# A change to a kernel

A Trainium2 kernel in raw Bass. Each change is traced through the code before it is run; then its result is given, and at the end why.

## The inputs

From the reference program:

~~~python
D_MODEL = 1024
BATCH = 1
SEQ = 512
DEPTH = 2
GRID_W = 64
CTX_LEN = 256
N_EVEN = (DEPTH + 1) // 2
N_ODD = DEPTH // 2
RMS_EPS = 1e-6
POOL_WIDTH = D_MODEL // 2
POOL_WINDOWS = (2, 4, 8, 16)
POOL_GROUP = POOL_WIDTH // len(POOL_WINDOWS)
HG_WIDTH = D_MODEL // 2
HG_HEAD_DIM = 128
HG_HEADS = HG_WIDTH // HG_HEAD_DIM
HG_CHUNK = 64
AB_IN = POOL_WIDTH + 5 * HG_WIDTH
AB_MIX = POOL_WIDTH + HG_WIDTH
ATT_HEAD_DIM = 128
ATT_HEADS = D_MODEL // ATT_HEAD_DIM
ATT_KV_HEADS = 2
ATT_GROUP = ATT_HEADS // ATT_KV_HEADS
ATT_IN = (ATT_HEADS + 2 * ATT_KV_HEADS) * ATT_HEAD_DIM
Q_BLOCK = 128
ROPE_THETA = 10000.0
FFN_HIDDEN = ((8 * D_MODEL + 3 * 256 - 1) // (3 * 256)) * 256
F32 = jnp.float32
N_A_LAYERS = DEPTH // 2
N_B_LAYERS = DEPTH - N_A_LAYERS
GATED_NORM_EPS = 1e-5
SSM_EXPAND = 2
SSM_D_INNER = SSM_EXPAND * D_MODEL
SSM_HEAD_DIM = 64
SSM_N_HEADS = SSM_D_INNER // SSM_HEAD_DIM
SSM_N_GROUPS = 8
SSM_D_STATE = 128
SSM_CONV = 4
SSM_CHUNK = 128
FFN_DIM = 2816
def setup_inputs(seed=0):
    out = dict(first_inputs(seed))
    for name, value in second_inputs(seed + 1).items():
        if name != "x":
            out[name + "_2"] = value
    return out
def setup_inputs(seed=0):
    import zlib
    import numpy as np
    out = dict(_drawn_inputs(seed))
    spreads = {}
    factors = {'norm_g': 2.796,
     'hg_lower': 8.0,
     'hg_onorm_g': 8.0,
     'att_qnorm_g': 8.0,
     'att_knorm_g': 8.0,
     'a_norm_2': 4.427,
     'ssm_conv_b_2': 4.906,
     'ssm_d_2': 200.0,
     'ssm_norm_2': 6.759,
     'kv_norm_2': 8.0,
     'b_norm_2': 8.0,
     'ffn_norm_2': 6.104}
    for name, (base, spread) in spreads.items():
        noise = np.random.default_rng([zlib.crc32(name.encode()), seed]).standard_normal(out[name].shape)
        drawn = base * np.exp(spread * noise) if base else spread * noise
        out[name] = __import__('jax').numpy.asarray(drawn.astype(out[name].dtype))
    for name, factor in factors.items():
        out[name] = (out[name] * factor).astype(out[name].dtype)
    return out
~~~

## The kernel

This version passes the check below. Parts that the changes do not touch are left out, as marked.

~~~python
import numpy as np
import concourse.bass as bass
from concourse import mybir
from contextlib import ExitStack
P = 128
D = 1024
ND = D // P
TL, TC = 512, 256
TA = TL + TC
HID = 2816
NH = HID // P
EPS = 1e-6
# ... lines 13 to 16 left out
CH = 128
NCH = TA // CH
HEADS = 4
LEVELS = (1, 2, 4, 8, 16, 32, 64)
# ... lines 21 to 42 left out
def upto(taken, n, seed=0):
    return taken[0], taken[1] + n + seed
# ... lines 45 to 47 left out
    def take(self, name, n):
        if name not in self.sems:
            self.sems[name], self.at[name] = self.make(name), 0
        base = self.at[name]
        self.at[name] += n
        return self.sems[name], base
def build(nc, xT, ctxT, cvec, vecs, cst, ada0n, ada0, ada1, w_ab_in, w_ab_out, w_pool, w_f0u, w_f0d, w_att_in, w_att_out,
# ... lines 55 to 58 left out
    with ctx:
# ... lines 60 to 112 left out
        cnt = Counts(lambda n: ctx.enter_context(nc.semaphore(n)))
# ... lines 114 to 161 left out
        class Gemm(Phase):
# ... lines 163 to 220 left out
            def pe(self, pe):
# ... lines 222 to 241 left out
                def turn(i, a):
# ... lines 243 to 245 left out
                    for n in range(SPL if head else 0, self.per):
                        bank = self.bank(n)
                        pe.wait_ge(mm_free, self.tile0 + self.per * i + n + 1 + NBANK - self.per)
                        both = self.ctx_rhs is not None and self.per * a + n >= self.ctx_from
                        first_tile = self.early is not None and not head and isinstance(i, int) and i == 0 and n == 0
                        for part in range(self.parts):
# ... lines 252 to 255 left out
                            if both and self.gate_ctx:
                                pe.wait_ge(*self.gate_ctx)
                            for rhs, dst in ((self.rhs, ps[bank][:, 0:self.t]),) + (
                                    ((self.ctx_rhs, self.ctx_out(n)),) if both else ()):
# ... lines 260 to 681 left out
        class Residual(Phase):
# ... lines 683 to 686 left out
            def ready(self, k):
                return (self.added[0], self.added[1] + k + 1)
# ... lines 689 to 843 left out
        class LatChainSide(Side):
            def __init__(self, add_gain, tail, gain, shift):
# ... lines 846 to 848 left out
                self.norm, self.hi, self.lo = cnt.take("lc_norm", ND), cnt.take("lc_hi", ND), cnt.take("lc_lo", ND)
# ... lines 850 to 947 left out
        class Start(Phase):
            def __init__(self):
# ... lines 950 to 954 left out
                self.in_ps, self.copied, self.turned = cnt.take("st_rows", 4), cnt.take("st_copied", 4), cnt.take("st_turned", 1)
# ... lines 956 to 964 left out
            def pe(self, pe):
                pe.wait_ge(*upto(self.c_ready, 1))
                for k in range(ND):
                    pe.wait_ge(*upto(self.w_in[k], 16))
                    for q in range(4):
                        last = nc.tensor.matmul(ps[q][0:2, :], c_silu[:, k], ada_n[k][:, 512 * q:512 * q + 512], start=k == 0, stop=k == ND - 1)
                        if k == ND - 1:
                            last.then_inc(self.in_ps[0], 1)
# ... lines 973 to 983 left out
            def act(self, act):
# ... lines 985 to 997 left out
                for q in range(4):
                    act.wait_ge(*upto(self.in_ps, q + 1))
# ... lines 1000 to 1012 left out
        class AdaEnd(Phase):
            def __init__(self, layer, a, b, gates, gate):
                super().__init__()
                self.layer, self.a, self.b, self.gates, self.gate = layer, a, b, gates, gate
                self.ready = cnt.take("mods_ready", 1)
                self.done = upto(self.ready, 1)
            def dve(self, dve):
# ... lines 1020 to 1031 left out
                sig(nc.vector, last, self.ready)
        z = arena("z", [P, 24, TA], 48 * K)
        LAT, CTX = slice(TC, TA), slice(0, TC)
        lbv, omlv = small[:, 8:16], small[:, 16:24]
        f_ready = cnt.take("hg_f", 2 * HEADS)
        def z_evac_act(g, act, i, a):
            funcs = {0: [ACT.Copy] * 4, 1: [ACT.Silu] * 4}.get(a, [ACT.Silu, ACT.Sigmoid, ACT.Sigmoid, ACT.Copy])
            if a == 4:
                act.wait_ge(ada_used, 4 + 2 * 32)
            for n in range(4):
                act.wait_ge(chunk_done, g.tile(i, n))
                dst = z[:, 4 * i + n]
                nc.scalar.activation(dst[:, LAT], g.out(n), funcs[n])
                nc.scalar.activation(dst[:, CTX], g.ctx_out(n), funcs[n]).then_inc(mm_free, 1)
                if a >= 2 and n >= 2:
                    back, head = n - 2, a - 2
                    d = 4 * back + head
                    f = z[:, 9 + 4 * head + back]
                    act.wait_ge(mm_free, NBANK + g.tile0 + 4 * i + n)
                    nc.scalar.activation(f, f, ACT.Identity, scale=omlv[:, d:d + 1], bias=lbv[:, d:d + 1]).then_inc(f_ready[0], 1)
        PW = 8 + TC + 8 + TL + 8
        p_buf = [arena(f"p_buf{i}", [P, PW], 120 * K + 3200 * i) for i in range(3)]
        p_edge = at("p_edge", [P, 4, 32], made["ssd_mask"][0])
        hmask = arena("hmask", [P, 5, P], 129 * K + 512)
        class HgPrep(Phase):
            def __init__(self):
                super().__init__()
                self.val = loaded(2)
                self.diff, self.lb = cnt.take("lb_diff", 1), cnt.take("lb_ready", 1)
            def sp(self, sp):
                a, w = CST["pool_edge"]
                sp.dma_start(p_edge[:, :, :].rearrange("p g t -> p (g t)"), cst[:, a:a + w]).then_inc(phase_in, 16)
                a, w = CST["hg_mask"]
                sp.dma_start(hmask[:, :, :].rearrange("p l t -> p (l t)"), cst[:, a:a + w]).then_inc(phase_in, 16)
            def dve(self, dve):
                sig(nc.vector, nc.vector.tensor_tensor(small[:, 24:32], V("hg_lower", 0, 8), V("hg_lower", 8, 8), ALU.subtract), self.diff)
                dve.wait_ge(self.lb[0], self.lb[1] + 1)
                vstep(nc.vector.tensor_scalar(omlv, lbv, -1.0, 1.0, ALU.mult, ALU.add))
            def act(self, act):
                act.wait_ge(self.diff[0], self.diff[1] + 1)
                sig(nc.scalar, nc.scalar.activation(lbv, small[:, 24:32], ACT.Sigmoid), self.lb)
        class Windows:
            def __init__(self, edges):
                self.edges = edges
                self.ready = cnt.take("pool_y", 4)
            def dve(self, g, dve, turn):
                if turn == 0:
                    dve.wait_ge(phase_in, self.edges)
                    dve.wait_ge(mm_free, NBANK + g.tile0 + 4)
                    for i in range(3):
                        last = nc.vector.memset(p_buf[i][:], 0.0)
                    vstep(last)
                for w in (2 * turn, 2 * turn + 1):
                    u, half = z[:, w], 1 << w
                    nc.vector.tensor_copy(p_buf[2][:, 8:8 + TC], u[:, CTX])
                    vstep(nc.vector.tensor_copy(p_buf[2][:, 16 + TC:16 + TC + TL], u[:, LAT]))
                    src = 2
                    for j in range(w + 1):
                        step, dst = 1 << j, j % 2
                        n = PW - 2 * step + 1
                        vstep(nc.vector.tensor_tensor(p_buf[dst][:, 0:n], p_buf[src][:, 0:n], p_buf[src][:, step:step + n], ALU.add))
                        src = dst
                    s_ctx, s_lat = p_buf[src][:, 8 - half:8 - half + TC], p_buf[src][:, 16 + TC - half:16 + TC - half + TL]
                    for e, v in enumerate((s_ctx[:, 0:8], s_ctx[:, TC - 8:TC], s_lat[:, 0:8], s_lat[:, TL - 8:TL])):
                        last = nc.vector.tensor_tensor(v, v, p_edge[:, w, 8 * e:8 * e + 8], ALU.mult)
                    vstep(last)
                    nc.vector.scalar_tensor_tensor(u[:, CTX], s_ctx, 0.5 / half, u[:, CTX], ALU.mult, ALU.subtract)
                    sig(nc.vector, nc.vector.scalar_tensor_tensor(u[:, LAT], s_lat, 0.5 / half, u[:, LAT], ALU.mult, ALU.subtract), self.ready)
        hg_q = [[arena(f"hg_q{b}{d}", [P, TA], (6 * b + 3 * d) * K) for d in range(2)] for b in range(2)]
        hg_k = [[arena(f"hg_k{b}{d}", [P, TA], (12 + 6 * b + 3 * d) * K) for d in range(2)] for b in range(2)]
        hg_t = [arena(f"hg_t{d}", [P, TA], (24 + 3 * d) * K) for d in range(2)]
        hg_a = [arena(f"hg_a{b}", [P, NCH, P], (30 + 3 * b) * K) for b in range(2)]
        v_tok = [arena(f"v_tok{b}", [P, NCH, P], (36 + 3 * b) * K) for b in range(2)]
        k_tok = [arena(f"k_tok{d}", [P, NCH, P], (42 + 3 * d) * K) for d in range(2)]
        h_st = [[arena(f"h_st{d}{i}", [P, P], 120 * K + 512 * (5 * d + i)) for i in range(NCH - 1)] for d in range(2)]
        p_w = arena("p_w", [P, 4, P], 125 * K)
        t_end = lambda b, d: small[:, 32 + 12 * b + 6 * d:38 + 12 * b + 6 * d]
        mix_hi = [arena(f"mix_hi{k}", [P, TA], (48 + 3 * (k if k < 4 else 8 + 4 * (k - 4))) * K, f32r) for k in range(8)]
        mix_lo = [arena(f"mix_lo{k}", [P, TA], (48 + 3 * (4 + k if k < 3 else 10 if k == 3 else 9 + 4 * (k - 4))) * K, f32r) for k in range(8)]
        TAIL_POOL = {2: (0, 3), 3: (1,), 4: (2,)}
        class Hgrn(Phase):
            def __init__(self, gate, windows):
                super().__init__()
# ... lines 1115 to 1121 stand in the diff
                self.rstd, self.o_read, self.gated = cnt.take("hg_rstd", n), cnt.take("hg_o_read", n), cnt.take("hg_gated", n)
                self.mix_hi, self.mix_lo = cnt.take("hg_mix_hi", n), cnt.take("hg_mix_lo", n)
                self.pool_hi, self.pool_lo = cnt.take("pool_hi", 4), cnt.take("pool_lo", 4)
                self.in_ps = cnt.take("hg_in_ps", 15 * n)
                self.uses = []
                for h in range(n + 1):
                    t = h - 1
                    self.uses += [("diag", h), ("v", h), ("level", h, 0)] if h < n else []
                    self.uses += [("k", t, 0)] if t >= 0 else []
                    self.uses += [("level", h, 1)] if h < n else []
# ... lines 1132 to 1141 stand in the diff
                return two[(0, 1, 3)[self.uses.index(use) % 3]]
            def chunks(self, *use):
                return self.slot(*use)[:, 0:TA].rearrange("p (c t) -> p c t", c=NCH)
            def ready(self, *use):
                return upto(self.in_ps, self.uses.index(use) + 1)
            def freed(self, what, h, i=0):
                if what == "diag":
                    return upto(self.diag, h + 1)
                if what == "v":
                    return upto(self.v_read, h + 1)
                if what == "level":
                    return upto(self.masked, 5 * h + i + 1) if i < 5 else upto(self.blocks, 2 * h + i - 4)
                if what == "k":
                    return upto(self.k_read, 2 * h + i + 1)
                if what == "kv":
                    return upto(self.chained, h + 1)
                if what == "sum":
                    return upto(self.sum_read, h + 1)
                return upto(self.pool_lo, self.pool_at.index(h) + 1)
            def order(self, d):
                return [1, 0, 5, 4, 3, 2] if d else list(range(NCH))
            def sp(self, sp):
                sp.wait_ge(*upto(self.windows.ready, 4))
                sp.dma_start(p_w[:, :, :], w_pool).then_inc(phase_in, 16)
            def pe(self, pe):
                pe.wait_ge(*self.gate)
                def open_slot(*use):
                    at_ = self.uses.index(use)
                    if at_ >= 3:
                        pe.wait_ge(*self.freed(*self.uses[at_ - 3]))
                    return self.chunks(*use)
# ... lines 1173 to 1180 stand in the diff
                                last = nc.tensor.matmul(dst[:, c], k, q, start=True, stop=True)
                            else:
                                first = lambda a: a.rearrange("p (n s t) -> p n s t", s=2, t=half)[:, :, 0]
                                last = nc.tensor.matmul(first(dst[:, c]), k, first(q), start=True, stop=True)
                        last.then_inc(self.in_ps[0] if d else self.half_read[0], 1)
                def turned(dst, src, n):
                    for c in range(n):
                        last = nc.tensor.transpose(dst[:, c], src[:, c * CH:(c + 1) * CH], ident[:])
                    last.then_inc(self.in_ps[0], 1)
                def tail_k(t, d):
                    dst = open_slot("k", t, d)
                    pe.wait_ge(*upto(self.stepped, 14 * t + 13 + d))
                    for i, c in enumerate(self.order(d)[:-1]):
                        last = nc.tensor.transpose(dst[:, i], hg_k[t % 2][d][:, c * CH:(c + 1) * CH], ident[:])
                    last.then_inc(self.in_ps[0], 1)
                def tail_kv(t, d):
                    dst = open_slot("kv", t, d)
                    pe.wait_ge(*upto(self.k_read, 2 * t + d + 1))
                    for i, c in enumerate(self.order(d)[:-1]):
                        last = nc.tensor.matmul(dst[:, i], k_tok[d][:, i], v_tok[t % 2][:, c], start=True, stop=True)
                    last.then_inc(self.in_ps[0], 1)
                def tail_o(t):
                    if t >= 1:
                        pe.wait_ge(*upto(self.o_read, t))
                    pe.wait_ge(*upto(self.masked, 5 * t + 5))
                    pe.wait_ge(*upto(self.blocks, 2 * t + 2))
                    pe.wait_ge(*upto(self.chained, t + 1))
                    for c in range(NCH):
                        dst = two[2][:, c * CH:(c + 1) * CH]
                        states = [(d, self.order(d).index(c) - 1) for d in range(2) if self.order(d).index(c)]
                        nc.tensor.matmul(dst, v_tok[t % 2][:, c], hg_a[t % 2][:, c], start=True, stop=False)
                        for j, (d, i) in enumerate(states):
                            last = nc.tensor.matmul(dst, h_st[d][i][:], hg_q[t % 2][d][:, c * CH:(c + 1) * CH], start=False, stop=j == len(states) - 1)
                    last.then_inc(self.o_ready[0], 1)
                def tail_pool(g):
                    open_slot("pool", g)
                    dst = self.slot("pool", g)
                    pe.wait_ge(phase_in, self.val)
                    pe.wait_ge(*upto(self.windows.ready, 4))
                    nc.tensor.matmul(dst[:, 0:512], p_w[:, g], z[:, g, 0:512], start=True, stop=True)
                    nc.tensor.matmul(dst[:, 512:TA], p_w[:, g], z[:, g, 512:TA], start=True, stop=True).then_inc(self.in_ps[0], 1)
                def tail_sum(t):
                    open_slot("sum", t)
                    dst, sq = self.slot("sum", t), z[:, 10 + 4 * t]
                    pe.wait_ge(*upto(self.o_sq, t + 1))
                    nc.tensor.matmul(dst[:, 0:512], ones[:], sq[:, 0:512], start=True, stop=True)
                    nc.tensor.matmul(dst[:, 512:TA], ones[:], sq[:, 512:TA], start=True, stop=True).then_inc(self.in_ps[0], 1)
                for h in range(HEADS + 1):
                    t = h - 1
                    if h < HEADS:
                        q, v = z[:, 8 + 4 * h], z[:, 11 + 4 * h]
                        dst = open_slot("diag", h)
                        pe.wait_ge(*upto(self.k_ready, 2 * h + 2))
                        for c in range(NCH):
                            for d in range(2):
                                last = nc.tensor.matmul(dst[:, c], hg_k[h % 2][d][:, c * CH:(c + 1) * CH], q[:, c * CH:(c + 1) * CH], start=d == 0, stop=d == 1)
                        last.then_inc(self.in_ps[0], 1)
                        turned(open_slot("v", h), v, NCH)
                        level(h, 0)
                    if t >= 0:
                        tail_k(t, 0)
                    if h < HEADS:
                        level(h, 1)
                    if t >= 0:
                        tail_k(t, 1)
                    if h < HEADS:
                        level(h, 2)
                    if t >= 0:
                        tail_kv(t, 0)
# ... lines 1250 to 1265 stand in the diff
                def keys(h):
                    for d in range(2):
                        if h >= 2:
                            act.wait_ge(*upto(self.k_read, 2 * (h - 2) + 2))
                        act.wait_ge(*upto(f_ready, 2 * h + d + 1))
                        nc.scalar.activation(hg_k[h % 2][d][:], z[:, 9 + 4 * h + d], ACT.Identity, scale=-1.0, bias=ones[:, 0:1]).then_inc(self.k_ready[0], 1)
                def block(h, l):
                    half, src = LEVELS[l], self.chunks("level", h, l)
                    act.wait_ge(*self.ready("level", h, l))
                    act.wait_ge(*upto(self.masked, 5 * h + 5))
                    for n in range(CH // (2 * half)):
                        lo, hi = slice(2 * half * n, 2 * half * n + half), slice(2 * half * n + half, 2 * half * n + 2 * half)
# ... lines 1278 to 1283 stand in the diff
                for h in range(HEADS + 1):
                    t = h - 1
                    if h < HEADS:
                        act.wait_ge(*self.ready("v", h))
# ... lines 1288 to 1305 stand in the diff
                    if t >= 0:
                        act.wait_ge(*self.ready("sum", t))
# ... lines 1308 to 1314 stand in the diff
                        nc.scalar.copy(mix_hi[4 + t][:], z[:, 11 + 4 * t]).then_inc(self.mix_hi[0], 1)
            def dve(self, dve):
                def queries(h):
                    for d in range(2):
                        if h >= 2:
                            dve.wait_ge(*upto(self.o_ready, h - 1))
                        dve.wait_ge(*upto(f_ready, 2 * h + d + 1))
                        nc.vector.tensor_tensor(hg_q[h % 2][d][:], z[:, 8 + 4 * h], z[:, 9 + 4 * h + d], ALU.mult).then_inc(self.q_ready[0], 1)
                def step(h, l):
                    half, b = LEVELS[l], h % 2
                    n = TA // (2 * half)
                    for d in range(2):
                        t = self.prod(h, d, l)
                        nxt = t_end(b, d) if l == 6 else self.prod(h, d, l + 1, flat=True)
                        q, k = (x_[:, :].rearrange("p (n s t) -> p n s t", s=2, t=half) for x_ in (hg_q[b][d], hg_k[b][d]))
                        qs, ks = (0, 1) if d else (1, 0)
                        if l:
                            dve.wait_ge(*upto(self.stepped, 14 * h + 2 * l + d - 1))
                        else:
# ... lines 1334 to 1341 stand in the diff
                def mask(h, l):
                    dve.wait_ge(*self.ready("level", h, l))
                    dve.wait_ge(*(upto(self.masked, 5 * h + l) if l else upto(self.diag, h + 1)))
                    m = hmask[:, l:l + 1].bitcast(mybir.dt.uint32).to_broadcast([P, NCH, P])
                    nc.vector.copy_predicated(hg_a[h % 2][:, :, :], m, self.chunks("level", h, l)).then_inc(self.masked[0], 1)
                dve.wait_ge(*self.gate)
                queries(0)
                dve.wait_ge(phase_in, self.windows.edges)
                for h in range(HEADS + 1):
                    t = h - 1
                    if h < HEADS:
                        dve.wait_ge(*self.ready("diag", h))
                        nc.vector.tensor_tensor(hg_a[h % 2][:, :, :], self.chunks("diag", h), ident[:, :].unsqueeze(1).to_broadcast([P, NCH, P]),
                                                ALU.mult).then_inc(self.diag[0], 1)
                        for l in range(4):
                            step(h, l)
                            mask(h, l)
                    if t >= 0:
                        for d in range(2):
                            dve.wait_ge(*self.ready("kv", t, d))
                        if t >= 1:
                            dve.wait_ge(*upto(self.o_ready, t))
                        for i in range(NCH - 1):
                            for d in range(2):
                                kv = self.chunks("kv", t, d)[:, i]
                                c = self.order(d)[i]
                                if i:
                                    last = nc.vector.scalar_tensor_tensor(h_st[d][i][:], h_st[d][i - 1][:], t_end(t % 2, d)[:, c:c + 1], kv, ALU.mult, ALU.add)
                                else:
                                    last = nc.vector.tensor_copy(h_st[d][0][:], kv)
                            if i < NCH - 2:
                                vstep(last)
                        sig(nc.vector, last, self.chained)
# ... lines 1375 to 1380 stand in the diff
                                                       mix_hi[g][:].bitcast(f32), ALU.mult, ALU.subtract).then_inc(self.pool_lo[0], 1)
                    if t >= 0:
                        dve.wait_ge(*upto(self.rstd, t + 1))
# ... lines 1384 to 1391 stand in the diff
                        step(h, 6)
# ... lines 1393 to 1398 stand in the diff
                return v if flat else v.rearrange("p (n s) -> p n s", s=2)
        def y_evac(dst, cdst=None):
            def act(g, act, i, a):
                for n in range(g.per):
                    for j in range(n * g.parts, (n + 1) * g.parts) if g.hi_act else ():
                        g.after_chunk(act, i, j)
                    act.wait_ge(chunk_done, g.tile(i, n))
                    ins = nc.scalar.copy(dst[:, bass.ds(g.per * i + n, 1)].rearrange("p o t -> p (o t)"), g.out(n))
                    if cdst is not None:
                        ins = nc.scalar.copy(cdst[:, bass.ds(g.per * i + n, 1)].rearrange("p o t -> p (o t)"), g.ctx_out(n))
                    ins.then_inc(mm_free, 1)
            return act
        class Swiglu:
            def __init__(self, t, hi_buf, lo_buf):
                self.t, self.hi_buf, self.lo_buf = t, hi_buf, lo_buf
                self.silu, self.gated, self.hi = cnt.take("silu_ready", NH), cnt.take("swiglu_gated", NH), cnt.take("hid_hi_ready", NH)
            def hid(self, buf, i, q):
                return buf[:, bass.ds(2 * i + q, 1), 0:self.t].rearrange("p o t -> p (o t)")
            def act(self, g, act, i, a):
                for q in range(2):
                    act.wait_ge(chunk_done, g.tile(i, 2 * q))
                    if g.hi_act:
                        g.after_chunk(act, i, 2 * q)
                    nc.scalar.activation(wk[q][:, 0:self.t], g.out(2 * q), ACT.Silu).then_inc(self.silu[0], 1)
                    if g.hi_act:
                        g.after_chunk(act, i, 2 * q + 1)
                    act.wait_ge(self.gated[0], self.gated[1] + 2 * i + q + 1)
                    nc.scalar.copy(self.hid(self.hi_buf, i, q), g.out(2 * q + 1)).then_inc(self.hi[0], 1)
                    g.side.act(act, i, q)
            def dve(self, g, dve, i, a):
                for q in range(2):
                    val = g.out(2 * q + 1)
                    dve.wait_ge(chunk_done, g.tile(i, 2 * q + 1))
                    dve.wait_ge(self.silu[0], self.silu[1] + 2 * i + q + 1)
                    nc.vector.tensor_tensor(val, wk[q][:, 0:self.t], val, ALU.mult).then_inc(self.gated[0], 1)
                    dve.wait_ge(self.hi[0], self.hi[1] + 2 * i + q + 1)
                    nc.vector.tensor_tensor(self.hid(self.lo_buf, i, q), val, self.hid(self.hi_buf, i, q).bitcast(f32),
                                            ALU.subtract).then_inc(mm_free, 2)
                    g.side.dve(dve, i, q)
        r_cos = arena("r_cos", [P, TL], 114 * K)
        r_sin = arena("r_sin", [P, TL], 116 * K)
        r_swap = [arena("r_swap0", [P, TL], 96 * K), arena("r_swap1", [P, TL], 118 * K)]
        r_sq = [arena(f"r_sq{i}", [P, TA], (84 + 3 * i) * K) for i in range(2)]
        r_rs = [arena(f"r_rs{i}", [P, TA if i >= 8 else TL], (90 + 2 * i if i < 3 else 10 + 2 * i if i < 9 else 29) * K) for i in range(10)]
        SWAP = [(i + 16) % 32 for i in range(32)]
        class HeadSide(Side):
            def __init__(self, heads, chain, tables_free):
                self.heads, self.chain, self.val, self.tables_free = heads, chain, loaded(2), tables_free
                n = len(heads)
                self.head_sq, self.head_sum, self.head_rstd = cnt.take("head_sq", n), cnt.take("head_sum", n), cnt.take("head_rstd", n)
                self.product = None
                self.last_q = max(m for m, (_, t, _) in enumerate(heads) if t == TL)
            def sums(self, m):
                return (ps[7][:], None) if self.heads[m][1] == TL else (ps[4 + m % 2][:], ps[4 * (m % 2)][:, 0:TC])
            def sp(self, sp, i, j):
                if isinstance(i, int) and (i, j) == (1, 0):
                    sp.wait_ge(*self.tables_free)
                    for name, dst in (("cos1", r_cos), ("sin1", r_sin)):
                        a, w = CST[name]
                        sp.dma_start(dst[:], cst[:, a:a + w]).then_inc(phase_in, 16)
            def dve_first(self, dve):
                self.chain.dve_first(dve)
            def act(self, act, i, n):
                t = 4 * i + n
                if t < 4:
                    self.chain.act(act, i, n)
                if t < len(self.heads):
                    x_, w, _ = self.heads[t]
                    act.wait_ge(mm_free, NBANK + self.product.tile0 + t + 1)
                    if t >= 2:
                        act.wait_ge(*upto(self.head_sum, t - 1))
                    nc.scalar.activation(r_sq[t % 2][:, 0:w], x_, ACT.Square).then_inc(self.head_sq[0], 1)
                m = t - 1
                if 0 <= m < len(self.heads):
                    w, r = self.heads[m][1], r_rs[m]
                    lat, ctx_ = self.sums(m)
                    act.wait_ge(*upto(self.head_sum, m + 1))
                    if ctx_ is not None:
                        astep(nc.scalar.activation(r[:, TL:w], ctx_, ACT.Ln, scale=1.0 / P, bias=epsv[:, 0:1]))
                    astep(nc.scalar.activation(r[:, 0:TL], lat, ACT.Ln, scale=1.0 / P, bias=epsv[:, 0:1]))
# ... lines 1479 to 1495 left out
        class Rope(Phase):
# ... lines 1497 to 1502 left out
            def dve(self, dve):
                dve.wait_ge(phase_in, self.side.val)
                for j, (x_, t, gain) in enumerate(self.side.heads):
                    w, q = r_swap[j % 2][:], x_[:, 0:TL]
                    dve.wait_ge(*upto(self.side.head_rstd, j + 1))
                    sig(nc.vector, nc.vector.scalar_tensor_tensor(x_, x_, gain, r_rs[j][:, 0:t], ALU.mult, ALU.mult), self.head_normed)
# ... lines 1509 to 1737 left out
        class Dilated(Phase):
            def __init__(self, product, tokens, early):
# ... lines 1740 to 1748 left out
                self.diff, self.mixed = cnt.take("hg_stepped", 2 * n), cnt.take("hg_gated", n)
# ... lines 1750 to 1963 left out
        class DtSide(Side):
            def __init__(self, gate):
                self.gate, self.val = gate, loaded(2)
                self.dtw_hi, self.dtw_lo = cnt.take("lc_hi", 1), cnt.take("lc_lo", 1)
                self.dt_in_ps, self.dt_pos, self.dt_act = cnt.take("hg_half_read", 1), cnt.take("lc_norm", 1), cnt.take("hg_k_ready", 3)
# ... lines 1969 to 1979 left out
            def pe(self, pe, i, n):
# ... lines 1981 to 1988 left out
                if (i, n) == (3, 1):
                    pe.wait_ge(*upto(self.dt_dve, 5))
                    for q, src in enumerate((d_cs, d_dt, d_t[0])):
                        for c in range(4):
                            nc.tensor.transpose(ps[6][:, (q * 4 + c) * NSH:(q * 4 + c + 1) * NSH], src[:, c * CH:(c + 1) * CH], ident[0:NSH, 0:NSH])
# ... lines 1994 to 2026 left out
            def dve(self, dve, i, n):
# ... lines 2028 to 2054 left out
                if (i, n) == (1, 3):
# ... lines 2056 to 2059 left out
                    for c in range(4):
                        last = nc.vector.tensor_tensor_scan(d_cs[:, c * CH:(c + 1) * CH], ones[0:NSH, :], e[:, c * CH:(c + 1) * CH], 0.0, ALU.mult, ALU.add)
                    sig(nc.vector, last, self.dt_dve, 3)
                    v = d_cs[:, :].rearrange("p (c t) -> p c t", c=4)
                    sig(nc.vector, nc.vector.tensor_tensor(e[:, :].rearrange("p (c t) -> p c t", c=4), v[:, :, CH - 1:CH].to_broadcast([NSH, 4, CH]), v,
                                            ALU.subtract), self.dt_dve)
                if (i, n) == (2, 2):
                    dve.wait_ge(*upto(self.dt_act, 3))
                    for c in range(4):
                        last = nc.vector.tensor_scalar(s[:, c * NSH:(c + 1) * NSH], ident[0:NSH, 0:NSH], d_ec[:, c * CH + CH - 1:c * CH + CH], None, ALU.mult)
                    sig(nc.vector, last, self.dt_dve)
                    for q, (src, both) in enumerate(((d_cs, cs_two), (d_ec, ec_two))):
                        dve.wait_ge(*upto(self.cs_hi, q + 1))
                        nc.vector.tensor_tensor(both[NSH:2 * NSH, :], src[:], both[0:NSH, :].bitcast(f32), ALU.subtract).then_inc(self.cs_lo[0], 1)
        class Ssd(Phase):
# ... lines 2075 to 2095 left out
            def pe(self, pe):
                tiles = lambda g: ([zx[:, 16 + 2 * g + t] for t in range(2)], zx[:, 32 + g], zx[:, 40 + g])
                def turned_x(g, c2):
                    pe.wait_ge(*upto(self.prev, max(0, 4 * g - 1)))
                    for c in (2 * c2, 2 * c2 + 1):
                        for t in range(2):
                            col = (c % 2) * 256 + t * P
                            last = nc.tensor.transpose(ps[c2][:, col:col + P], tiles(g)[0][t][:, c * CH:(c + 1) * CH], ident[:])
                    last.then_inc(self.xt[0], 1)
                def head(g):
# ... lines 2106 to 2108 left out
                    for c in range(4):
                        last = nc.tensor.transpose(ps[2][:, c * P:(c + 1) * P], b[:, c * CH:(c + 1) * CH], ident[:])
                    last.then_inc(self.bt[0], 1)
                    pe.wait_ge(*upto(self.xdt, 2 * g + 1))
                    for c in range(4):
                        last = nc.tensor.matmul(ps[0][:, c * P:(c + 1) * P], b[:, c * CH:(c + 1) * CH], cc[:, c * CH:(c + 1) * CH], start=True, stop=True)
# ... lines 2115 to 2159 left out
                for g in range(NG):
# ... lines 2161 to 2180 left out
                    for t in range(2):
                        for c in range(4):
                            last = nc.tensor.matmul(ps[6 + t][:, c * P:(c + 1) * P], s_prev[:, c, t * P:(t + 1) * P], cc[:, c * CH:(c + 1) * CH], start=True, stop=True)
# ... lines 2184 to 2244 left out
            def dve(self, dve):
                a, w = VEC["d_skip"]
                def parts(x_, c2):
                    return x_[:, 2 * c2:2 * c2 + 2, :].rearrange("p c (h q) -> p c h q", h=4)
# ... lines 2249 to 2281 left out
                for g in range(NG):
# ... lines 2283 to 2301 left out
                    for k in range(4):
                        for t in range(2):
                            x_, e = zx[:, 16 + 2 * g + t], s_e[t][:]
# ... lines 2305 to 2313 left out
                            elif k == 2:
                                ins = nc.vector.scalar_tensor_tensor(e, x_, vec[:, a + 2 * g + t:a + 2 * g + t + 1], e, ALU.mult, ALU.add)
                            else:
                                ins = nc.vector.tensor_tensor(x_, e, zx[:, 2 * g + t], ALU.mult)
# ... lines 2318 to 2507 left out
        block = ctx.enter_context(nc.Block())
        @block.sync
# ... lines 2510 to 2512 left out
        @block.gpsimd
# ... lines 2514 to 2516 left out
        @block.scalar
# ... lines 2518 to 2520 left out
        @block.vector
# ... lines 2522 to 2524 left out
        @block.tensor
# ... lines 2526 to 2531 left out
def tables():
# ... lines 2533 to 2550 left out
    put("hg_mask", np.stack([(s_ // (2 * half) == t_ // (2 * half)) & (s_ // half != t_ // half) for half in LEVELS[:5]], 1).astype(np.float32))
# ... lines 2552 to 2630 left out
~~~

## The check

Each version is built for the chip and then run in the instruction-level simulator with its race detector on. The run must end, and the outputs must be finite and agree with the reference within bounds. A version can fail by a data race, a semaphore race, a deadlock, NaN or inf, wrong values, a read of memory that it has not written, or a refusal by the build. The simulator fills memory that was never written with NaN and refuses most reads of bytes that still belong to an earlier tile.

## Change 1, to the kernel above

~~~diff
--- before.py
+++ after.py
@@ -1115,7 +1115,8 @@
                 self.gate, self.windows, self.val = gate, windows, loaded(1)
                 n = HEADS
                 self.k_ready, self.q_ready = cnt.take("hg_k_ready", 2 * n), cnt.take("hg_q_ready", 2 * n)
-                self.stepped, self.half_read = cnt.take("hg_stepped", 14 * n), cnt.take("hg_half_read", 7 * n)
+                self.stepped, self.half_read = cnt.take("hg_stepped", 14 * n), cnt.take("hg_half_read", n)
+                self.joined = cnt.take("lc_lo", 12 * n)
                 self.diag, self.masked, self.blocks = cnt.take("hg_diag", n), cnt.take("hg_masked", 5 * n), cnt.take("hg_blocks", 2 * n)
                 self.v_read, self.k_read, self.chained = cnt.take("hg_v_read", n), cnt.take("hg_k_read", 2 * n), cnt.take("hg_chained", n)
                 self.o_ready, self.o_sq, self.sum_read = cnt.take("hg_o_ready", n), cnt.take("hg_o_sq", n), cnt.take("hg_sum_read", n)
@@ -1132,10 +1133,10 @@
                     self.uses += [("k", t, 1)] if t >= 0 else []
                     self.uses += [("level", h, 2)] if h < n else []
                     self.uses += [("kv", t, 0), ("kv", t, 1)] if t >= 0 else []
-                    self.uses += [("level", h, 3), ("level", h, 4)] if h < n else []
+                    self.uses += [("level", h, 3), ("level", h, 4), ("level", h, 5)] if h < n else []
                     self.uses += [("pool", g) for g in TAIL_POOL.get(h, ())]
                     self.uses += [("sum", t)] if t >= 0 else []
-                    self.uses += [("level", h, 5), ("level", h, 6)] if h < n else []
+                    self.uses += [("level", h, 6)] if h < n else []
                 assert len(self.uses) == 15 * n
                 self.pool_at = [g for h in sorted(TAIL_POOL) for g in TAIL_POOL[h]]
             def slot(self, *use):
@@ -1173,8 +1174,15 @@
                 def level(h, l):
                     half, b = LEVELS[l], h % 2
                     dst = open_slot("level", h, l)
+                    if l:
+                        k, q = self.both(h)
+                        pe.wait_ge(*upto(self.joined, 12 * h + 2 * l))
+                        for c in range(NCH):
+                            last = nc.tensor.matmul(dst[:, c], k[:, c * CH:(c + 1) * CH], q[:, c * CH:(c + 1) * CH], start=True, stop=True)
+                        last.then_inc(self.in_ps[0], 1)
+                        return
                     for d in range(2):
-                        pe.wait_ge(*(upto(self.stepped, 14 * h + 2 * l + d - 1) if l else upto(self.q_ready, 2 * h + d + 1)))
+                        pe.wait_ge(*upto(self.q_ready, 2 * h + d + 1))
                         for c in range(NCH):
                             k, q = hg_k[b][d][:, c * CH:(c + 1) * CH], hg_q[b][d][:, c * CH:(c + 1) * CH]
                             if d == 0:
@@ -1250,16 +1258,16 @@
                         tail_kv(t, 1)
                     if h < HEADS:
                         level(h, 3)
+                        level(h, 4)
                     if t >= 0:
                         tail_o(t)
                     if h < HEADS:
-                        level(h, 4)
+                        level(h, 5)
                     for g in TAIL_POOL.get(h, ()):
                         tail_pool(g)
                     if t >= 0:
                         tail_sum(t)
                     if h < HEADS:
-                        level(h, 5)
                         level(h, 6)
                 pe.wait_ge(*self.freed("sum", HEADS - 1))
             def act(self, act):
@@ -1278,6 +1286,20 @@
                         nc.scalar.copy(hg_a[h % 2][lo, :, hi], src[lo, :, hi])
                         last = nc.scalar.copy(hg_a[h % 2][hi, :, lo], src[hi, :, lo])
                     last.then_inc(self.blocks[0], 1)
+                def join(h, l):
+                    half = LEVELS[l]
+                    k_both, q_both = (x_.rearrange("p (n s t) -> p n s t", s=2, t=half) for x_ in self.both(h))
+                    if l == 1:
+                        act.wait_ge(*upto(self.q_ready, 2 * h + 2))
+                        act.wait_ge(*self.ready("diag", h))
+                    else:
+                        act.wait_ge(*self.ready("level", h, l - 1))
+                    for d in range(2):
+                        q, k = (x_[:, :].rearrange("p (n s t) -> p n s t", s=2, t=half) for x_ in (hg_q[h % 2][d], hg_k[h % 2][d]))
+                        qs, ks = (0, 1) if d else (1, 0)
+                        act.wait_ge(*upto(self.stepped, 14 * h + 2 * l + d - 1))
+                        nc.scalar.copy(q_both[:, :, qs], q[:, :, qs])
+                        nc.scalar.copy(k_both[:, :, ks], k[:, :, ks]).then_inc(self.joined[0], 1)
                 nc.scalar.preload_act_table_set(LN_EXP)
                 act.wait_ge(*self.gate)
                 keys(0)
@@ -1288,18 +1310,28 @@
                         if h >= 2:
                             act.wait_ge(*upto(self.o_ready, h - 1))
                         nc.scalar.copy(v_tok[h % 2][:, :, :], self.chunks("v", h)).then_inc(self.v_read[0], 1)
-                    if t >= 0:
-                        for d in range(2):
+                    for d in range(2):
+                        if h < HEADS:
+                            join(h, 1 + d)
+                        if t >= 0:
                             act.wait_ge(*self.ready("k", t, d))
                             if t >= 1:
                                 act.wait_ge(*upto(self.chained, t))
                             nc.scalar.copy(k_tok[d][:, 0:NCH - 1], self.chunks("k", t, d)[:, 0:NCH - 1]).then_inc(self.k_read[0], 1)
+                    if h < HEADS:
+                        join(h, 3)
                     if h + 1 < HEADS:
                         keys(h + 1)
+                    if h < HEADS:
+                        join(h, 4)
+                        join(h, 5)
                     if t >= 0:
                         sq = z[:, 10 + 4 * t]
                         act.wait_ge(*upto(self.o_ready, t + 1))
                         sig(nc.scalar, nc.scalar.activation(sq, two[2][:, 0:TA], ACT.Square), self.o_sq)
+                    if h < HEADS:
+                        join(h, 6)
+                        block(h, 5)
                     for g in TAIL_POOL.get(h, ()):
                         act.wait_ge(*self.ready("pool", g))
                         nc.scalar.activation(mix_hi[g][:], self.slot("pool", g)[:, 0:TA], ACT.Copy, scale=V("pool_scale", g)).then_inc(self.pool_hi[0], 1)
@@ -1308,7 +1340,6 @@
                         sig(nc.scalar, nc.scalar.activation(sq, self.slot("sum", t)[:, 0:TA], ACT.Ln, scale=1.0 / P, bias=epsv[:, 0:1]), self.sum_read)
                         nc.scalar.activation(sq, sq, ACT.Exp, scale=-0.5).then_inc(self.rstd[0], 1)
                     if h < HEADS:
-                        block(h, 5)
                         block(h, 6)
                     if t >= 0:
                         act.wait_ge(*upto(self.gated, t + 1))
@@ -1334,8 +1365,10 @@
                             dve.wait_ge(*upto(self.q_ready, 2 * h + d + 1))
                             dve.wait_ge(*upto(self.k_ready, 2 * h + d + 1))
                         nc.vector.tensor_tensor(nxt, t[:, :, 0], t[:, :, 1], ALU.mult)
-                        dve.wait_ge(*(self.ready("level", h, l) if d else upto(self.half_read, 7 * h + l + 1)))
-                        if l == 0:
+                        if l:
+                            dve.wait_ge(*upto(self.joined, 12 * h + 2 * l - 1 + d))
+                        else:
+                            dve.wait_ge(*(self.ready("level", h, l) if d else upto(self.half_read, h + 1)))
                             dve.wait_ge(*self.ready("diag", h))
                         nc.vector.tensor_tensor(q[:, :, qs], q[:, :, qs], t[:, :, ks:ks + 1].to_broadcast([P, n, half]), ALU.mult)
                         nc.vector.tensor_tensor(k[:, :, ks], k[:, :, ks], t[:, :, qs:qs + 1].to_broadcast([P, n, half]), ALU.mult).then_inc(self.stepped[0], 1)
@@ -1375,6 +1408,7 @@
                     if h < HEADS:
                         step(h, 4)
                         mask(h, 4)
+                        step(h, 5)
                     for g in TAIL_POOL.get(h, ()):
                         dve.wait_ge(*upto(self.pool_hi, self.pool_at.index(g) + 1))
                         nc.vector.scalar_tensor_tensor(mix_lo[g][:], self.slot("pool", g)[:, 0:TA], V("pool_scale", g),
@@ -1384,8 +1418,6 @@
                         ho = z[:, 11 + 4 * t]
                         sig(nc.vector, nc.vector.scalar_tensor_tensor(ho, two[2][:, 0:TA], V("onorm"), z[:, 10 + 4 * t], ALU.mult, ALU.mult), self.o_read)
                         nc.vector.tensor_tensor(ho, ho, z[:, 4 + t], ALU.mult).then_inc(self.gated[0], 1)
-                    if h < HEADS:
-                        step(h, 5)
                     if h + 1 < HEADS:
                         queries(h + 1)
                     if h < HEADS:
@@ -1393,6 +1425,8 @@
                     if t >= 0:
                         dve.wait_ge(*upto(self.mix_hi, t + 1))
                         nc.vector.tensor_tensor(mix_lo[4 + t][:], z[:, 11 + 4 * t], mix_hi[4 + t][:].bitcast(f32), ALU.subtract).then_inc(self.mix_lo[0], 1)
+            def both(self, h):
+                return z[:, 9 + 4 * h], z[:, 8 + 4 * h]
             def prod(self, h, d, l, flat=False):
                 n = TA >> l
                 v = hg_t[d][:, TA - 2 * n:TA - n] if l else z[:, 9 + 4 * h + d]
~~~

### Trace

1. The diff, in order.
- Counters: `half_read` shrinks from 7n to n; new `joined` takes 12n = 48 on semaphore "lc_lo".
- `self.uses`: level 5 moves ahead of the pools and the sum.
- PE `level`: for l ≥ 1 there is one full matmul per chunk from `both(h)`, after a `joined` wait; l = 0 keeps two directions.
- PE loop: level 4 goes before `tail_o`, level 5 after it.
- ACT: new `join`, copying into z[9+4h] and z[8+4h]; its calls are interleaved; `block(h, 5)` moves before the pools.
- DVE `step`: for l ≥ 1 the wait is on `joined`; `step(h, 5)` moves before the pools.
- `both(h)` returns k in z[9+4h], q in z[8+4h].

2. Counts. `half_read` is incremented only by level 0, d = 0: 4 times, and step waits for h+1. Joined at (l=1, d=0) of head h reaches 12h+1; DVE waits for 12h+2·1−1+0 = 12h+1. At (3, 1): 12h+6 against 12h+6−1+1. At (6, 1): 12h+12, and PE waits for 12h+2·6. Head 3 ends at 48. `stepped` still makes 14 per head; join(l, d) waits for 14h+2l+d−1, exactly the completion of step(l−1, d). These agree.

3. Is the merged product the same quantity? For d = 0, qs = 1 and ks = 0: second halves of q and first halves of k. For d = 1 the reverse. Every column of both buffers is thus filled at each level. For s in a first half and t in the second of one block, the product is k0·q0; the mirrored case is k1·q1. `hg_mask` keeps just those places for l < 5, and `block` copies just those for 5 and 6. Some of the other places differ from before, but all of them are discarded. At level 1, half = 2 gives n = 192; at level 6, half = 64 gives n = 6, so blocks align with 128-column chunks.

4. Does join overwrite live z data? z[9+4h] is f for d = 0. Its readers are keys(h), queries(h) d = 0, and step(h, 0) d = 0, which reads `prod(h, 0, 0)` three times. join(h, 1) waits for q_ready 2h+2 and stepped 14h+1; the latter comes from the last of those reads, and that step had itself waited for k_ready. z[8+4h] is read by both queries and the diag matmuls: q_ready 2h+2 and `ready("diag", h)` cover them. Step(h, 0) d = 1 reads z[10+4h], which join never writes.

5. Reuse between levels. join(h, l) for l ≥ 2 waits for `ready("level", h, l - 1)`, incremented by the last matmul of that level, before either buffer is rewritten. The uncounted q copy precedes the counted k copy on ACT, a strict FIFO engine by the Trainium skill's TensorE page. DVE's write of hg_q or hg_k at level l waits for the copy that reads it. PE no longer reads hg_q/hg_k at l ≥ 1 except in the tails, so the removed waits on level readiness protect nothing there. At l = 0 the half_read, level and diag waits remain.

6. A suspicion about aliases: mix_hi[4+t] is at 48+3(8+4t) K, that is z slot 8+4t, and mix_lo[4+t] is slot 9+4t, the two joined buffers. mix_hi[4+t] is written by ACT in iteration t+1; ACT passed `block(t, 6)`, with `ready("level", t, 6)`, in iteration t. So the last matmul read is over. mix_lo[4+t] waits for mix_hi t+1, inheriting that. The low pool tiles use slots 4, 5, 6 and 10, none of them a joined slot; ordering there is by the unchanged pool position after older tails. Slot 10 (g = 3, h = 2) follows head 0's rstd/gated use.

7. Slot order. For h = 1: diag 9, v 10, L0 11, k 12, L1 13, k 14, L2 15, kv 16, kv 17, L3 18, L4 19, L5 20, sum 21, L6 22. PE opens in that order. h = 2: diag 23 through L5 34, pool 35, pool 36, sum 37, L6 38. h = 4 covers 54 to 59, so the total is 60 = 15·4. Each chunk is 512 bytes, so six chunks never straddle a 2 KiB bank.

8. Deadlock, head 0. L1 (3) needs diag freed and joined 2. join(0, 1) needs stepped 1 and 2, from step(0, 0), which needs only L0. join 2 needs L1 and step 1; so the chain goes on. DVE runs step 4, mask 4, step 5; join 5 needs L4 and step 4; L5 (7) needs masked 3; join 6 needs L5 and step 5; step 6 needs join 6; L6 (8) needs masked 4. No cycle.

9. Head 1. k at 12 is issued before L1, while ACT does join(1, 1) before that copy; the join needs only PE work through L0. k at 14 needs masked 6 (mask(1, 0)). L2 (15) needs k_read 1, after join(1, 1). kv 17 needs k_read 2, after join(1, 2), which needs L1 and step(1, 1). L4 (19) now precedes `tail_o(0)` and needs chained 1; DVE gets there after mask(1, 3), needing kv 16 and 17 and L3, all earlier on PE, and no o_ready for t = 0. ACT join 4 and 5 precede the o_ready wait; L4 comes before `tail_o`, and join 5 needs no L5. `tail_o` then needs chained and head 0's masks, all done.

10. Head 2 is tightest: sum 37 needs slot 34, L5, freed by blocks 5. block(2, 5) precedes the pool copies on ACT and follows join(2, 6), which needs step(2, 5), itself before DVE's pools. L6 38 needs pool_lo 1, reachable after pool_hi 1. For t = 1, DVE's o_ready 1 is from `tail_o(0)`, already issued. Head 3: sum 52 needs L4, L6 53 needs L5's block. Head 4: k 54 needs pool 51, k 55 needs sum 52, kv 56 needs block(3, 6), kv 57 k_read 7, sum 59 chained 4. All are produced earlier.

11. Buffer turnover. keys(h+1) rewrites the hg_k of h−1 after k_read 2h, just completed above it; joins reading it were already awaited by steps. queries(h+1) waits for o_ready h; the joins of h−1 were awaited by step(h−1, 6). Products in hg_t occupy separate ranges (0:384, 384:576, …), and each step from level 1 on waits for its predecessor's stepped count; step(h, 0) waits for q_ready and k_ready.

12. Is "lc_lo" shared unsafely? `LatChainSide` and `DtSide` take it too, with bases by construction order; the construction lines are left out. Inside Hgrn, ACT is its sole incrementer here, and PE and DVE both wait for the last value, 48, before leaving. Whether another user runs at the same time is not shown; nothing printed shows overlap.

13. Operands: ACT copies SBUF to SBUF with [P, n, half] patterns, legal; matmul output is to PSUM, inputs the fp32 arenas. Block 5 uses partitions starting at multiples of 32, as its unchanged code has it.

14. Weighing: no fault was found. The riskiest access is join(h, 1) over live f and q, closed by `upto(self.q_ready, 2 * h + 2)`, the diag wait and the stepped wait; next comes the mix alias, closed by block(t, 6). The residual doubt is the unseen placement of the other "lc_lo" users. A pass is forecast.

Verdict before the run: it passes the check (chance of passing: 87 in 100).

### Result

The version passed the check.

## Why change 1 passed

A near version deadlocked:

~~~text
DeadlockException: Deadlock detected!
simulate(): machine quiescent with 11 timeline(s) still parked — deadlock:
  Core 0: ACT waits for PE, PE waits for ACT.
  The program has branches, so an instruction said to be still to come may never run.
  Core 0: ACT is stuck at I-3493 (Activation, kernel.py:1339): hg_in_ps (Sem168) is 37 and must be >= 38. PE I-11982 (Matmult, kernel.py:1235) would add 1, but comes 2 instructions after I-11980, where PE is stuck; 22 more instructions would add to it.
[cut]
~~~

From that version to this one:

~~~diff
--- before.py
+++ after.py
@@ -1332,4 +1332,5 @@
                     if h < HEADS:
                         join(h, 6)
+                        block(h, 5)
                     for g in TAIL_POOL.get(h, ()):
                         act.wait_ge(*self.ready("pool", g))
@@ -1340,5 +1341,4 @@
                         nc.scalar.activation(sq, sq, ACT.Exp, scale=-0.5).then_inc(self.rstd[0], 1)
                     if h < HEADS:
-                        block(h, 5)
                         block(h, 6)
                     if t >= 0:
~~~

The narrow place is head 2, where the three PSUM slots rotate while level 5 now comes before the pools and the sum. `self.uses` puts level 5 at 34, the pools at 35 and 36, and sum 1 at 37. `open_slot` makes the sum wait for the release of use 34, which `freed` gives as `upto(self.blocks, 2 * h + i - 4)`, value 5, raised by `block(2, 5)`.

Here ACT runs `join(h, 6)` and then `block(h, 5)`, before it waits for any pool or sum. `join(2, 6)` needs `step(2, 5)`, which DVE issues before its own pool work, so use 34 is freed without the sum.

The near version left `block(h, 5)` after `act.wait_ge(*self.ready("sum", t))`. Its message fits: `ready` for use 37 asks for 38 and hg_in_ps is 37. PE is stuck at I-11980, two instructions before I-11982, the matmult that would add 1, which is likely the second one of `tail_sum(1)`. That PE wait is likely the one for `block(2, 5)`, which sat behind ACT's own wait. The rule comes from the code: `open_slot` waits for the use three back.

The value risk is closed by the waits of `join` before it overwrites z: `stepped` at every level, `q_ready` and the diag matmuls at level 1, and the previous level's matmuls from level 2 on. No run on a chip is shown.

The trace in hindsight. Step 10 decided it: sum 37 needs use 34, freed by blocks 5, and `block(2, 5)` precedes the pool copies. The near version's message confirms that count.

Step 8 is false in "step(0, 0), which needs only L0": for both directions it also waits for `q_ready`, `k_ready` and `self.ready("diag", h)`. Diag is use 0 and precedes L0, and `keys(0)` and `queries(0)` come first, so the absence of a cycle stands.

Step 12 rested on left-out lines for the other users of "lc_lo". The pass settles that doubt for the simulator run, not for a chip.

To carry over. When a use moves earlier in a rotating PSUM slot list, find the use three places later and check that the engine releasing the moved use does so before it waits for that later one, in every head, since the distances change where pools are added.
